# A change to a kernel

A Trainium2 kernel in raw Bass for eight cores. Each change is traced through the code before it is run; then its result is given, and at the end why.

## The reference

~~~python
import jax, jax.numpy as jnp
from jax import lax
D_MODEL = 2048
BATCH = 4
SEQ = 2048
DEPTH = 1
DEC_BATCH = 128
DEC_SEQ = 4
PAST_LEN = 16384
MIX_WIDTH = D_MODEL
C_CONV = MIX_WIDTH // 2
C_POOL = MIX_WIDTH - C_CONV
CONV_HEADS = 8
CONV_HEAD_DIM = C_CONV // CONV_HEADS
CONV_WIDTH = 31
POOL_WINDOWS = (2, 4, 8, 16)
N_POOL_GROUPS = len(POOL_WINDOWS)
POOL_GROUP = C_POOL // N_POOL_GROUPS
MAX_WINDOW = max(POOL_WINDOWS)
D_FF = 4 * D_MODEL
N_META = 16
EPS = 1e-6
def rmsnorm(x, g):
    xf = x.astype(jnp.float32)
    y = xf * lax.rsqrt(jnp.mean(xf * xf, axis=-1, keepdims=True) + EPS)
    return (y * g.astype(jnp.float32)).astype(x.dtype)
def head_layernorm(u, g, b):
    n, t, c = u.shape
    uf = u.astype(jnp.float32).reshape(n, t, CONV_HEADS, CONV_HEAD_DIM)
    mu = jnp.mean(uf, axis=-1, keepdims=True)
    var = jnp.mean(jnp.square(uf - mu), axis=-1, keepdims=True)
    y = ((uf - mu) * lax.rsqrt(var + EPS)).reshape(n, t, c)
    return (y * g.astype(jnp.float32) + b.astype(jnp.float32)).astype(u.dtype)
def depthwise_causal_conv(u_full, w_dw, b_dw):
    c = u_full.shape[-1]
    y = lax.conv_general_dilated(
        u_full, w_dw[:, None, :].astype(u_full.dtype), window_strides=(1,), padding='VALID',
        dimension_numbers=('NWC', 'WIO', 'NWC'), feature_group_count=c)
    return y + b_dw.astype(y.dtype)
def multiscale_pool(hist, xb, pos0, w_pool, pool_scale):
    L = hist.shape[1]
    T = xb.shape[1]
    z = jnp.concatenate([hist, xb], axis=1).astype(jnp.float32)
    csum = jnp.concatenate([jnp.zeros_like(z[:, :1]), jnp.cumsum(z, axis=1)], axis=1)
    pos = jnp.arange(T, dtype=jnp.float32) + pos0
    xf = xb.astype(jnp.float32)
    outs = []
    for gi, w in enumerate(POOL_WINDOWS):
        sl = slice(gi * POOL_GROUP, (gi + 1) * POOL_GROUP)
        s = csum[:, L + 1:L + 1 + T, sl] - csum[:, L + 1 - w:L + 1 - w + T, sl]
        cnt = jnp.minimum(jnp.float32(w), pos + 1.0)
        d = s / cnt[None, :, None] - xf[..., sl]
        outs.append(jnp.einsum('btc,cd->btd', d, w_pool[gi].astype(jnp.float32)))
    y = jnp.concatenate(outs, axis=-1) * pool_scale.astype(jnp.float32)
    return y.astype(xb.dtype)
def mixer(h, conv_hist, pool_hist, pos0, w_in, w_dw, b_dw, ln_g, ln_b, w_pool, pool_scale, w_out):
    proj = jnp.einsum('btd,de->bte', h, w_in)
    a = proj[..., :C_CONV]
    gate = proj[..., C_CONV:2 * C_CONV]
    xb = proj[..., 2 * C_CONV:]
    u = a * jax.nn.sigmoid(gate)
    u_full = jnp.concatenate([conv_hist.astype(u.dtype), u], axis=1)
    c = depthwise_causal_conv(u_full, w_dw, b_dw)
    c = jax.nn.silu(head_layernorm(c, ln_g, ln_b))
    p = multiscale_pool(pool_hist.astype(xb.dtype), xb, pos0, w_pool, pool_scale)
    y = jnp.einsum('bte,ed->btd', jnp.concatenate([c, p], axis=-1), w_out)
    new_conv = u_full[:, -(CONV_WIDTH - 1):]
    new_pool = jnp.concatenate([pool_hist.astype(xb.dtype), xb], axis=1)[:, -(MAX_WINDOW - 1):]
    return y, new_conv, new_pool
def sq_relu_mlp(h, w_up, w_down):
    a = jax.nn.relu(jnp.einsum('btd,df->btf', h, w_up))
    return jnp.einsum('btf,fd->btd', a * a, w_down)
def setup_inputs(seed: int = 0) -> dict:
    key = jax.random.key(seed)
    ks = jax.random.split(key, 20)
    f32 = jnp.float32
    n = lambda k, s, sc: jax.random.normal(k, s, f32) * sc
    return {
        "x_prompt": n(ks[0], (BATCH, SEQ, D_MODEL), 1.0),
        "x_sample": n(ks[1], (DEC_BATCH, DEC_SEQ, D_MODEL), 1.0),
        "state_conv": n(ks[2], (DEPTH, DEC_BATCH, CONV_WIDTH - 1, C_CONV), 0.5),
        "state_pool": n(ks[3], (DEPTH, DEC_BATCH, MAX_WINDOW - 1, C_POOL), 1.0),
        "meta_tokens": n(ks[4], (N_META, D_MODEL), 1.0),
        "norm_mix_g": 1.0 + n(ks[5], (DEPTH, D_MODEL), 0.02),
        "w_in": n(ks[6], (DEPTH, D_MODEL, 2 * C_CONV + C_POOL), D_MODEL ** -0.5),
        "w_dw": n(ks[7], (DEPTH, CONV_WIDTH, C_CONV), CONV_WIDTH ** -0.5),
        "b_dw": n(ks[8], (DEPTH, C_CONV), 0.02),
        "conv_ln_g": 1.0 + n(ks[9], (DEPTH, C_CONV), 0.02),
        "conv_ln_b": n(ks[10], (DEPTH, C_CONV), 0.02),
        "w_pool": n(ks[11], (DEPTH, N_POOL_GROUPS, POOL_GROUP, POOL_GROUP), POOL_GROUP ** -0.5),
        "pool_scale": 1.0 + n(ks[12], (DEPTH, C_POOL), 0.1),
        "w_out": n(ks[13], (DEPTH, C_CONV + C_POOL, D_MODEL), (C_CONV + C_POOL) ** -0.5),
        "norm_ffn_g": 1.0 + n(ks[14], (DEPTH, D_MODEL), 0.02),
        "w_up": n(ks[15], (DEPTH, D_MODEL, D_FF), D_MODEL ** -0.5),
        "w_down": n(ks[16], (DEPTH, D_FF, D_MODEL), D_FF ** -0.5),
        "final_norm_g": 1.0 + n(ks[17], (D_MODEL,), 0.02),
    }
def reference(x_prompt, x_sample, state_conv, state_pool, meta_tokens, norm_mix_g, w_in, w_dw, b_dw,
              conv_ln_g, conv_ln_b, w_pool, pool_scale, w_out, norm_ffn_g, w_up, w_down, final_norm_g):
    meta = jnp.broadcast_to(meta_tokens.astype(x_prompt.dtype)[None], (x_prompt.shape[0], N_META, D_MODEL))
    xp = jnp.concatenate([meta, x_prompt], axis=1)
    xs = x_sample
    nb = xp.shape[0]
    zero_conv = jnp.zeros((nb, CONV_WIDTH - 1, C_CONV), xp.dtype)
    zero_pool = jnp.zeros((nb, MAX_WINDOW - 1, C_POOL), xp.dtype)
    conv_p, pool_p, conv_s, pool_s = [], [], [], []
    for l in range(DEPTH):
        wl = (w_in[l], w_dw[l], b_dw[l], conv_ln_g[l], conv_ln_b[l], w_pool[l], pool_scale[l], w_out[l])
        yp, cp, pp = mixer(rmsnorm(xp, norm_mix_g[l]), zero_conv, zero_pool, 0, *wl)
        xp = xp + yp
        xp = xp + sq_relu_mlp(rmsnorm(xp, norm_ffn_g[l]), w_up[l], w_down[l])
        ys, cs, ps = mixer(rmsnorm(xs, norm_mix_g[l]), state_conv[l], state_pool[l], PAST_LEN, *wl)
        xs = xs + ys
        xs = xs + sq_relu_mlp(rmsnorm(xs, norm_ffn_g[l]), w_up[l], w_down[l])
        conv_p.append(cp); pool_p.append(pp); conv_s.append(cs); pool_s.append(ps)
    y_prompt = rmsnorm(xp, final_norm_g)[:, N_META:]
    y_sample = rmsnorm(xs, final_norm_g)
    new_conv_prompt = jnp.stack(conv_p, axis=0)
    new_pool_prompt = jnp.stack(pool_p, axis=0)
    new_conv_sample = jnp.stack(conv_s, axis=0)
    new_pool_sample = jnp.stack(pool_s, axis=0)
    return (y_prompt, y_sample, new_conv_prompt, new_pool_prompt, new_conv_sample, new_pool_sample)
~~~

## The kernel

This version passes the check below. Parts that the changes do not touch are left out, as marked.

~~~python
import contextlib
import numpy as np
import concourse.bass as bass
import concourse.mybir as mybir
from concourse.bass_utils import run_bass_kernel_spmd
F32 = mybir.dt.float32
BF16 = mybir.dt.bfloat16
AF = mybir.ActivationFunctionType
ALU = mybir.AluOpType
D = 2048
NPR = 1024
NH = 30
NS = 64
NSEQ = 16
PC = NH + NPR
NCOL = PC + NS
NTOK = NPR + NS
CC = 1024
DFF = 8192
EPS = 1e-6
WINDOWS = (2, 4, 8, 16)
UW = 1608
RW = 1600
XW = PC + NSEQ * 19
NR = 9
ARENA_BYTES = 212800
def bc(ap, dims):
    return bass.AP(ap.tensor, ap.offset, [list(ap.ap[0])] + [list(d) for d in dims])
TB = [(0, 512), (512, 512), (1024, 94)]
TBK = [(0, 512), (512, 512), (1024, 64)]
NG, GF = 4, 16
CA, CB0, CC0 = (448, 640), (0, 320), (320, 128)
PASS_A = [(960, 128), (448, 512)]
ROWS_C = [(0, 4), (4, 4), (8, 4), (12, 3), (15, 1)]
NLATE = 7
def up_blocks(g, f):
    return (1, 2, 0) if (g, f) == (NG - 1, GF - 1) else (0, 1, 2)
FIRST = [("g", 0), ("g", 1), ("a", 0), ("a", 1)]
MAIN = [("g", 2), ("x", 6), ("cv", 0), ("a", 2), ("ln", 0), ("g", 3), ("cv", 1), ("a", 3), ("ln", 1), ("x", 5), ("cv", 2),
# ... lines 40 to 42 left out
CHUNKS = FIRST + [("x", 7)] + [it for it in MAIN if it[0] in "gax"]
ROW = {"a": 0, "g": CC, "x": 2 * CC}
GATE_FIRST = [(0, 0), (0, 2), (0, 1), (1, 0), (1, 2), (1, 1)]
GATE_ORDER = GATE_FIRST + [(j, tb) for j in range(2, 8) for tb in range(3)]
JOIN, SUM0, SUM2 = 5, 1, 7
def build():
    nc = bass.Bass("TRN2", target_bir_lowering=False)
    dr = lambda n, s, k="ExternalInput": nc.dram_tensor(n, s, F32, kind=k).ap()
    xs0_d = dr("xs0", [8, 128, 1024])
    xs1_d = dr("xs1", [8, 128, 1024])
    xs2_d = dr("xs2", [128, 16 * 94])
    xr_d = dr("xr", [4, 128, 4 * NTOK])
    wq_d = dr("w_first", [4, 128, D])
# ... lines 56 to 73 left out
    with contextlib.ExitStack() as st:
        arena = st.enter_context(nc.sbuf_tensor("arena", [128, ARENA_BYTES // 4], F32))
        psum = st.enter_context(nc.psum_tensor("psum", [128, 8, 512], F32))
        sem = lambda n: st.enter_context(nc.semaphore(n))
        def view(off, dtype, nelem):
            nb = nelem * (4 if dtype == F32 else 2)
            assert off % 4 == 0 and nb % 4 == 0 and off + nb <= ARENA_BYTES, (off, nb)
            v = arena[:, off // 4:(off + nb) // 4]
            return v if dtype == F32 else v.bitcast(dtype)
        cur = [0]
        def alloc(nbytes):
            o = cur[0]
            cur[0] += (nbytes + 31) // 32 * 32
            return o
# ... lines 88 to 92 left out
        o_ring = alloc(NR * 4096)
# ... lines 94 to 107 left out
        GV = view(o_gv, F32, 48).rearrange("p (k c) -> p k c", k=3)
        PRM = view(o_prm, F32, 32).rearrange("p (j k) -> p j k", j=8)
        TAP = view(o_tap, F32, 256).rearrange("p (j k) -> p j k", j=8)
        I32 = view(o_i32, F32, 32)
        EPSC = view(o_eps, F32, 1)
        WP = view(o_wp, BF16, 2048).rearrange("p (g k d) -> p g k d", g=4, k=2)
        RSB = view(o_rs, F32, NCOL)
        UFP = view(o_ufp, F32, 752).rearrange("p (j t) -> p j t", j=8)
        XFP = view(o_xfp, F32, 752).rearrange("p (j t) -> p j t", j=8)
        RING = [view(o_ring + s * 4096, BF16, D) for s in range(NR)]
        WQ = view(o_ring, BF16, 4 * D).rearrange("p (n q e) -> p n q e", n=4, q=4)
        W16 = [r.rearrange("p (c e) -> p c e", c=16) for r in RING]
        WL = [view(o_ht + i * 4096, BF16, D) for i in range(NLATE)]
        WL16 = [r.rearrange("p (c e) -> p c e", c=16) for r in WL]
        HT = view(o_ht, BF16, 16 * NCOL).rearrange("p (c t) -> p c t", c=16)
        H2T = view(o_ht, BF16, 16 * NTOK).rearrange("p (c t) -> p c t", c=16)
        HC = view(o_hc, BF16, 16 * NTOK).rearrange("p (c t) -> p c t", c=16)
        AT = view(o_hc, BF16, 16 * NTOK).rearrange("p (c t) -> p c t", c=16)
        XS0 = view(o_hc, F32, 16 * 512).rearrange("p (c t) -> p c t", c=16)
        XS1 = view(o_p, F32, 16 * 512).rearrange("p (c t) -> p c t", c=16)
        XS2 = view(o_z, F32, 16 * 94).rearrange("p (c t) -> p c t", c=16)
        SQP = [view(o_z + 6016 + s * 4096, F32, 1024) for s in range(2)]
        SQ2 = view(o_z + 6016 + 8192, F32, 16 * 94)
        ACCP = [view(o_z + 20224 + s * 4096, F32, 1024) for s in range(2)]
        ACC2 = view(o_z + 28416, F32, 94)
        AF2 = [view(o_hc + s * NCOL * 4, F32, NCOL) for s in range(2)]
        XB = [view(o_p + s * XW * 4, F32, XW) for s in range(2)]
        SAB = [view(o_p + (2 + s) * XW * 4, F32, XW) for s in range(2)]
        PD = [view(o_p + 4 * XW * 4 + s * XW * 2, BF16, XW) for s in range(4)]
        U = [view(o_u + s * UW * 2, BF16, UW) for s in range(3)]
        R0 = [view(o_z + q * RW * 2, BF16, RW) for q in range(4)]
        R1 = [view(o_hc + 6 * NTOK * 2 + q * RW * 2, BF16, RW) for q in range(4)]
        RBUF = [R1 if j in (1, 3, 5) else R0 for j in range(8)]
        RPREV = (None, None, 0, 1, 2, 3, 4, 6)
        RSEM = [int(j in (1, 3, 5)) for j in range(8)]
        RNUM = (1, 1, 2, 2, 3, 3, 4, 5)
        C32 = [view(o_c32 + s * NTOK * 4, F32, NTOK) for s in range(2)]
        V = view(o_v, F32, NTOK)
        CB = view(o_cb, BF16, NTOK)
        CSQ = view(o_cb + NTOK * 2, BF16, NTOK)
        WT = [view(o_wt + s * 2048, BF16, 1024).rearrange("p (q k m) -> p q k m", q=4, k=8) for s in range(2)]
        SIG = [view(o_sig + s * NCOL * 4, F32, NCOL) for s in range(2)]
        X1 = [view(o_p + d * NTOK * 4, F32, NTOK) for d in range(8)] + [view(o_z + d * NTOK * 4, F32, NTOK) for d in range(8)]
        X1Q = [view(o_p, F32, 4 * NTOK), view(o_p + 16 * NTOK, F32, 4 * NTOK), view(o_z, F32, 4 * NTOK), view(o_z + 16 * NTOK, F32, 4 * NTOK)]
        RR = [view(o_z + 8 * NTOK * 4 + s * 2048, F32, 512) for s in range(3)]
        SQL = [view(o_z + 8 * NTOK * 4 + s * 2560, F32, 640) for s in range(2)]
        ACC = view(o_z + 8 * NTOK * 4 + 3 * 2048, F32, NTOK)
        ACC4 = ACC[:, 512:1024]
        def bank(b, n=512):
            return psum[:, b, 0:n]
# ... lines 158 to 160 left out
        OPEN_UNITS, LATER = 15, (4, 5, 6, 0, 7, 3, 1, 2)
        def unit(name, engine, b=None, reads=1):
            n = len(reader_of)
            if b is None:
                b = LATER[(n - OPEN_UNITS) % 8]
            units[name] = n
            count[engine] += reads
            reader_of.append((engine, count[engine]))
            RANK[name] = count[engine]
            BANK[name], PREV[name] = b, last_in[b]
            last_in[b] = reader_of[-1]
# ... lines 172 to 183 left out
        for tb, b in enumerate((3, 1, 2)):
# ... lines 185 to 198 left out
        WO_ORDER = [(d, tb) for d in range(14) for tb in range(3)] + [(d, tb) for tb in range(3) for d in (14, 15)]
        for d, tb in WO_ORDER:
# ... lines 201 to 223 left out
        def done(name):
            return units[name] + 1
        LAST = [max(done((kind, j, tb)) for tb in range(3)) for kind, j in CHUNKS]
        LAST += [done(("wo", d, 2)) for d in range(16)]
        for g in range(NG):
            LAST += [done(("up", g, f, up_blocks(g, f)[2])) for f in range(GF)]
            if g < NG - 1:
                LAST += [done(("dn", g, d, 2)) for d in range(16)]
        BLK_WO, BLK_UP = 24, 40
        HTD, SQN, ACN = {}, {}, {}
        for tb in range(2):
            for p in range(8):
                late = 9 if tb else p >= 5
                HTD[(tb, p)] = SQN[(tb, p)] = p + 1 + late
                ACN[(tb, p)] = p + (11 if tb else 4 * (p >= 4))
        SQN[2], ACN[2] = 6, 7
        GI = {jt: n + 1 for n, jt in enumerate(GATE_ORDER)}
        RSI = {}
        for k in range(3):
# ... lines 243 to 246 left out
        s_unit = sem("unit_done")
        s_read = {"act": sem("act_read_bank"), "dve": sem("dve_read_bank")}
        s_w = [sem("w_in%d" % i) for i in range(NR)]
        s_wl = [sem("w_late_in%d" % i) for i in range(NLATE)]
        s_wq = [sem("w_first_in%d" % i) for i in range(4)]
        s_x0 = [sem("x0_in%d" % i) for i in range(8)]
        s_x1 = [sem("x1_in%d" % i) for i in range(8)]
        s_x2 = sem("x2_in")
# ... lines 255 to 260 left out
        s_sq, s_acc = sem("square"), sem("sum_step")
        s_hta, s_htd = sem("ht_act"), sem("ht_dve")
# ... lines 263 to 271 left out
        def sync_program():
            eng = nc.sync
            eng.dma_start(out=GV, in_=gv_d.rearrange("p (k c) -> p k c", k=3)).then_inc(s_gv, 16)
            for i in range(8):
                eng.dma_start(out=XS0[:, 2 * i:2 * i + 2, :], in_=xs0_d[i].rearrange("p (c t) -> p c t", c=2)).then_inc(s_x0[i], 16)
                if i == 3:
                    eng.dma_start(out=XS2, in_=xs2_d.rearrange("p (c t) -> p c t", c=16)).then_inc(s_x2, 16)
                    eng.wait_ge(s_wq[0], 16)
            eng.wait_ge(s_wq[2], 16)
            for i in range(8):
                eng.dma_start(out=XS1[:, 2 * i:2 * i + 2, :], in_=xs1_d[i].rearrange("p (c t) -> p c t", c=2)).then_inc(s_x1[i], 16)
            eng.dma_start(out=PRM, in_=prm_d.rearrange("p (j k) -> p j k", j=8)).then_inc(s_par, 16)
            eng.dma_start(out=TAP, in_=tap_d.rearrange("p (j k) -> p j k", j=8)).then_inc(s_par, 16)
            eng.dma_start(out=I32, in_=i32_d).then_inc(s_par, 16)
            def load_xhist(k):
                if k == 0:
                    eng.wait_ge(s_acc, ACN[(1, 7)])
                    eng.wait_ge(s_hta, 16)
                if k >= 2:
                    eng.wait_ge(s_pool, k - 1)
                eng.dma_start(out=XB[k % 2][:, PC:XW], in_=xph_d[7 - k]).then_inc(s_xh[k % 2], 16)
            def load_r(j):
                eng.wait_ge(s_read["dve"], max(RANK[("a", j, tb)] for tb in range(3)))
                eng.wait_ge(s_u, j + 1)
                if RPREV[j] is not None:
                    eng.wait_ge(s_unit, done(("cv", RPREV[j], 2)))
                for q in range(4):
                    eng.dma_start(out=RBUF[j][q], in_=bc(U[j % 3][32 * q:32 * q + 32, :], [[2, 4], [1, RW]])).then_inc(s_r[RSEM[j]], 16)
# ... lines 300 to 337 left out
        def gpsimd_program():
            eng = nc.gpsimd
            def load_w(b):
                if b < BLK_WO:
                    src = win_d[b - 4]
                elif b < BLK_UP:
                    src = wout_d[b - BLK_WO]
                else:
                    g, i = divmod(b - BLK_UP, 32)
                    src = wup_d[16 * g + i] if i < 16 else wdn_d[16 * g + i - 16]
                if b >= NR:
                    eng.wait_ge(s_unit, LAST[b - NR])
                eng.dma_start(out=RING[b % NR], in_=src).then_inc(s_w[b % NR], 16)
            def load_hist(j):
                if j >= 3:
                    eng.wait_ge(s_r[RSEM[j - 3]], 64 * RNUM[j - 3])
                eng.dma_start(out=U[j % 3][:, PC:PC + NSEQ * 34], in_=uch_d[j]).then_inc(s_hist[j % 3], 16)
            def sig_times_rs(j, tb):
                c0, n = TB[tb]
                eng.wait_ge(s_sig, GI[(j, tb)])
                eng.tensor_tensor(out=SIG[j % 2][:, c0:c0 + n], in0=SIG[j % 2][:, c0:c0 + n], in1=RSB[:, c0:c0 + n], op=ALU.mult
                                  ).then_inc(s_sgr, 1)
            for q in range(4):
                eng.dma_start(out=WQ[:, :, q, :], in_=wq_d[q].rearrange("p (n e) -> p n e", n=4)).then_inc(s_wq[q], 16)
            eng.memset(onesf, 1.0).then_inc(s_const, 1)
            eng.memset(onesb, 1.0 / 128.0).then_inc(s_const, 1)
            eng.memset(EPSC, EPS).then_inc(s_const, 1)
# ... lines 365 to 393 left out
        def tensor_program():
            eng = nc.tensor
            def begin(name):
                if PREV[name]:
                    engine, rank = PREV[name]
                    eng.wait_ge(s_read[engine], rank)
                return BANK[name]
            def weights(b):
                eng.wait_ge(s_w[b % NR], 16 * (b // NR + (b % NR >= 4)))
                return b % NR
            def proj(name, slot, tb):
                c0, n = TB[tb]
                b = begin(name)
                for c in range(16):
                    ins = eng.matmul(bank(b, n), W16[slot][:, c, :], HT[:, c, c0:c0 + n], start=(c == 0), stop=(c == 15))
                ins.then_inc(s_unit, 1)
            def sum_squares(k, tb, src, steps):
                c0, n = (TBK if k else TB)[tb]
                b = begin(("ss", k, tb))
                eng.wait_ge(s_acc, steps)
                eng.matmul(bank(b, n), onesf, src[:, c0:c0 + n], start=True, stop=True).then_inc(s_unit, 1)
            def sum_pairs(tb):
                b = begin(("ss", 0, tb))
                eng.wait_ge(s_acc, ACN[(tb, 7)])
                eng.matmul(bank(b), onesf, ACCP[tb][:, 0:512], start=True, stop=False)
                eng.matmul(bank(b), onesf, ACCP[tb][:, 512:1024], start=False, stop=True).then_inc(s_unit, 1)
            def scaled(tb, c):
                if c % 2 == 0:
                    eng.wait_ge(s_hta, 8 * tb + c // 2 + 1)
                else:
                    eng.wait_ge(s_htd, HTD[(tb, c // 2)])
            eng.wait_ge(s_const, 6)
            for c in range(16):
                if c % 4 == 0:
                    eng.wait_ge(s_wq[c // 4], 16)
                scaled(0, c)
                for n, (kind, j) in enumerate(FIRST):
                    b = begin((kind, j, 0))
                    ins = eng.matmul(bank(b), W16[n][:, c, :], HT[:, c, 0:512], start=(c == 0), stop=(c == 15))
                    if c == 15:
                        ins.then_inc(s_unit, 1)
            for c in range(16):
                scaled(1, c)
                for n, (kind, j) in enumerate(FIRST):
                    if n == 3 and c < JOIN:
                        continue
                    b = begin((kind, j, 1)) if c == (JOIN if n == 3 else 0) else BANK[(kind, j, 1)]
                    for k in range(JOIN + 1) if n == 3 and c == JOIN else (c,):
                        ins = eng.matmul(bank(b), W16[n][:, k, :], HT[:, k, 512:1024], start=(k == 0), stop=(k == 15))
                    if c == 15:
                        ins.then_inc(s_unit, 1)
                if c == SUM0:
                    sum_pairs(0)
                if c == SUM2:
                    b = begin(("ss", 0, 2))
                    eng.wait_ge(s_acc, ACN[2])
                    eng.matmul(bank(b, 94), onesf, ACC2, start=True, stop=True).then_inc(s_unit, 1)
                    b = begin("four")
                    for n in range(4):
                        for k in range(16):
                            ins = eng.matmul(bank(b)[:, 94 * n:94 * n + 94], W16[n][:, k, :], HT[:, k, 1024:NCOL], start=(k == 0),
                                             stop=(k == 15))
                    ins.then_inc(s_unit, 1)
            slot = weights(4)
            b = begin(("x", 7, 0))
            for c in range(16):
                ins = eng.matmul(bank(b), W16[slot][:, c, :], HT[:, c, 0:512], start=(c == 0), stop=(c == 15))
                if c == 7:
                    sum_pairs(1)
            ins.then_inc(s_unit, 1)
            proj(("x", 7, 1), slot, 1)
            proj(("x", 7, 2), slot, 2)
            def conv(j):
                eng.wait_ge(s_wt, j + 1)
                eng.wait_ge(s_r[RSEM[j]], 64 * RNUM[j])
                for tb, (c0, n) in enumerate(TBK):
                    b = begin(("cv", j, tb))
                    for k in range(8):
                        o = c0 + 8 * (k // 2) + k % 2
                        for q in range(4):
# ... lines 474 to 479 left out
                            ins = eng.matmul(dst, WT[j % 2][:, q, k, :], rhs, start=(k == 0), stop=(k == 7))
                    ins.then_inc(s_unit, 1)
            def layer_norm(j):
                eng.wait_ge(s_cb, 6 * j + 6)
                for tb, (c0, n) in enumerate(TBK):
                    b = begin(("mu", j, tb))
                    eng.matmul(bank(b, n), onesb, CB[:, c0:c0 + n], start=True, stop=True).then_inc(s_unit, 1)
                    b = begin(("e2", j, tb))
                    eng.matmul(bank(b, n), onesb, CSQ[:, c0:c0 + n], start=True, stop=True).then_inc(s_unit, 1)
            def pool_mm(gi):
                eng.wait_ge(s_wp, 16)
                eng.wait_ge(s_pool, 8 - 2 * gi)
                for tb, (c0, n) in enumerate(TBK):
                    for oc in range(2):
                        b = begin(("pm", gi, oc, tb))
                        for kc in range(2):
# ... lines 496 to 501 left out
                            ins = eng.matmul(out, WP[:, gi, kc, oc * 128:(oc + 1) * 128], rhs, start=(kc == 0), stop=(kc == 1))
                        ins.then_inc(s_unit, 1)
            def out_part(d, tb, slot, chunks, first, last):
                c0, n = TBK[tb]
                b = begin(("wo", d, tb)) if first else BANK[("wo", d, tb)]
                for c in chunks:
                    ins = eng.matmul(bank(b, n), W16[slot][:, c, :], HC[:, c, c0:c0 + n], start=(first and c == chunks[0]),
                                     stop=(last and c == chunks[-1]))
                if last:
                    ins.then_inc(s_unit, 1)
            most = [0, 1, 2, 3, 4, 5, 6] + list(range(10, 16))
            n = 5
# ... lines 514 to 562 left out
            def last_block(d):
                i = d - (16 - NLATE)
                if i < 0:
                    return W16[weights(BLK_UP + 32 * (NG - 1) + 16 + d)]
                eng.wait_ge(s_wl[i], 16)
                return WL16[i]
            def last_down(out, wd, c0, n):
                for f in range(16):
                    ins = eng.matmul(out, wd[:, f, :], AT[:, f, c0:c0 + n], start=(f == 0), stop=(f == 15))
                return ins
            def last_squares(k, c0, n, steps):
                b = begin(("ss", 2, k))
                eng.wait_ge(s_acc, steps)
                eng.matmul(bank(b, n), onesf, ACC[:, c0:c0 + n], start=True, stop=True).then_inc(s_unit, 1)
# ... lines 577 to 592 left out
            def rows_c(q):
                d0, nd = ROWS_C[q]
                b = begin(("dc", q))
                for i in range(nd):
                    ins = last_down(bank(b)[:, n * i:n * i + n], last_block(d0 + i), c0, n)
                    if q == 0 and i == 1:
                        last_squares(0, *CB0, ACC_B)
                ins.then_inc(s_unit, 1)
# ... lines 601 to 605 left out
            for i in range(4):
                eng.matmul(bank(b, n), onesf, ACC4[:, n * i:n * i + n], start=(i == 0), stop=False)
            eng.wait_ge(s_sq, SQ_LAST[("c", 3)])
            for i in range(3):
                eng.matmul(bank(b, n), onesf, SQL[1][:, n * i:n * i + n], start=False, stop=False)
            eng.wait_ge(s_sq, SQ_LAST[("c", 4)])
            eng.matmul(bank(b, n), onesf, SQL[0][:, 0:n], start=False, stop=True).then_inc(s_unit, 1)
        ACC_STEP, SQ_STEP = {}, {}
        na, ns = 18, 17
        for d, tb in WO_ORDER:
# ... lines 616 to 620 left out
        SQ_LAST, ACC_LAST = {}, {}
# ... lines 622 to 628 left out
        ACC_A, ACC_B, ACC_C = ACC_LAST[("a", 15)], ACC_LAST[("b", 15)], ACC_LAST[("c", 2)]
        def scalar_program():
            eng = nc.scalar
            def got(name):
                eng.wait_ge(s_unit, done(name))
                return BANK[name]
            def rsqrt_row(k, tb):
                c0, n = (TBK if k else TB)[tb]
                i = RSI[(k, tb)]
                b = got(("ss", k, tb))
                eng.activation(out=RSB[:, c0:c0 + n], in_=bank(b, n), func=AF.Ln, scale=1.0 / D, bias=EPSC).then_inc(s_read["act"], 1)
                eng.wait_ge(s_read["act"], RANK[("ss", k, tb)])
                eng.activation(out=RSB[:, c0:c0 + n], in_=RSB[:, c0:c0 + n], func=AF.Exp, scale=-0.5).then_inc(s_rs, 1)
            def prepare(tb, p):
                src = (XS0, XS1)[tb]
                eng.wait_ge((s_x0, s_x1)[tb][p], 16)
                eng.activation(out=HT[:, 2 * p, 512 * tb:512 * tb + 512], in_=src[:, 2 * p, :], func=AF.Identity,
                               scale=GV[:, 0, 2 * p:2 * p + 1]).then_inc(s_hta, 1)
                if p >= 3:
                    eng.wait_ge(s_acc, ACN[(tb, p - 2)])
                elif p >= 1 and tb == 1:
                    eng.wait_ge(s_acc, ACN[(0, 7)])
                dst = SQP[p % 2] if p else ACCP[tb]
                eng.activation(out=dst, in_=src[:, 2 * p:2 * p + 2, :].rearrange("p c t -> p (c t)"), func=AF.Square
                               ).then_inc(s_sq, 1)
            def sigmoid(j, tb):
                c0, n = TB[tb]
                eng.wait_ge(s_read["dve"], RANK[("g", j, tb)])
                eng.activation(out=SIG[j % 2][:, c0:c0 + n], in_=SIG[j % 2][:, c0:c0 + n], func=AF.Sigmoid).then_inc(s_sig, 1)
            tables = lambda name: eng.preload_act_table_set(name)
            LOGEXP, SIGM = "natural_log_exp_and_others", "sigmoid_and_others"
            tables(LOGEXP)
            eng.wait_ge(s_gv, 16)
            eng.wait_ge(s_const, 3)
            for p in range(8):
                prepare(0, p)
                if p == 4:
                    eng.wait_ge(s_x2, 16)
                    eng.activation(out=SQ2.rearrange("p (c t) -> p c t", c=16), in_=XS2, func=AF.Square).then_inc(s_sq, 1)
            for p in range(8):
                prepare(1, p)
                if p == 1:
                    rsqrt_row(0, 0)
                if p == 5:
                    rsqrt_row(0, 2)
            rsqrt_row(0, 1)
            tables(SIGM)
# ... lines 676 to 678 left out
            def conv_out(j):
                bias = PRM[:, j, 0:1]
                if j >= 2:
                    eng.wait_ge(s_ct, j - 1)
                if j >= 1:
                    eng.wait_ge(s_unit, done(("e2", j - 1, 2)))
                for tb, (c0, n) in enumerate(TBK):
                    b = got(("cv", j, tb))
                    eng.activation(out=CB[:, c0:c0 + n], in_=bank(b, n), func=AF.Identity, bias=bias).then_inc(s_cb, 1)
                    eng.activation(out=CSQ[:, c0:c0 + n], in_=bank(b, n), func=AF.Square, bias=bias).then_inc(s_cb, 1)
                    eng.activation(out=C32[j % 2][:, c0:c0 + n], in_=bank(b, n), func=AF.Identity, bias=bias
                                   ).then_inc(s_read["act"], 1)
            def norm_stats(j):
                if j >= 1:
                    eng.wait_ge(s_ct, j)
                for tb, (c0, n) in enumerate(TBK):
                    b = got(("mu", j, tb))
                    eng.activation(out=V[:, c0:c0 + n], in_=bank(b, n), func=AF.Square).then_inc(s_m2, 1)
                tables(LOGEXP)
                eng.wait_ge(s_read["dve"], RANK[("e2", j, 2)])
                eng.activation(out=V, in_=V, func=AF.Ln, bias=EPSC).then_inc(s_lv, 1)
                eng.wait_ge(s_lv, j + 1)
                eng.activation(out=V, in_=V, func=AF.Exp, scale=-0.5).then_inc(s_rstd, 1)
                tables(SIGM)
            def silu_gate(j):
                eng.wait_ge(s_z, j + 1)
                eng.activation(out=V, in_=C32[j % 2], func=AF.Sigmoid, bias=PRM[:, j, 2:3]).then_inc(s_sg, 1)
            due = None
            for kind, j in MAIN:
# ... lines 708 to 728 left out
            def square(k, d, tb):
                c0, n = TBK[tb]
                i = SQ_STEP[(k, d, tb)]
                if d == 0:
                    dst = ACC[:, c0:c0 + n]
                else:
                    dst = RR[i % 3][:, 0:n]
                    if i > 20:
                        eng.wait_ge(s_acc, ACC_BEFORE[i - 3])
                eng.activation(out=dst, in_=X1[d][:, c0:c0 + n], func=AF.Square).then_inc(s_sq, 1)
            ACC_BEFORE = {i: ACC_STEP[key] for key, i in SQ_STEP.items()}
# ... lines 740 to 754 left out
            def last_rsqrt(k, c0, n):
                b = got(("ss", 2, k))
                eng.activation(out=RSB[:, c0:c0 + n], in_=bank(b, n), func=AF.Ln, scale=1.0 / D, bias=EPSC).then_inc(s_read["act"], 1)
                eng.wait_ge(s_read["act"], RANK[("ss", 2, k)])
                eng.activation(out=RSB[:, c0:c0 + n], in_=RSB[:, c0:c0 + n], func=AF.Exp, scale=-0.5).then_inc(s_rs, 1)
            def last_square(k, i, src, dst):
                if i >= 3:
                    eng.wait_ge(s_acc, ACC_LAST[(k, i - 2)])
                eng.activation(out=dst, in_=src, func=AF.Square).then_inc(s_sq, 1)
            eng.wait_ge(s_at, 192)
            for d in range(16):
# ... lines 766 to 778 left out
            def times_g(d0, nd):
                for d in range(d0, d0 + nd):
                    eng.activation(out=X1[d][:, c0:c0 + n], in_=X1[d][:, c0:c0 + n], func=AF.Identity, scale=GV[:, 2, d:d + 1]
                                   ).then_inc(s_yg, 1)
            for q, (d0, nd) in enumerate(ROWS_C):
# ... lines 784 to 789 left out
                if q < 3:
                    eng.wait_ge(s_sq, SQ_LAST[("c", q)])
                    times_g(d0, nd)
            last_rsqrt(3, c0, n)
            eng.wait_ge(s_sq, SQ_LAST[("c", 4)])
            times_g(12, 4)
        def vector_program():
            eng = nc.vector
            def got(name):
                eng.wait_ge(s_unit, done(name))
                return BANK[name]
            acc_n = [0]
            def add_square(dst, src, i):
                eng.wait_ge(s_sq, i)
                if acc_n[0]:
                    eng.wait_ge(s_acc, acc_n[0])
                eng.tensor_tensor(out=dst, in0=dst, in1=src, op=ALU.add).then_inc(s_acc, 1)
                acc_n[0] += 1
            def prepare(tb, p):
                src = (XS0, XS1)[tb]
                eng.wait_ge((s_x0, s_x1)[tb][p], 16)
                eng.tensor_scalar(out=HT[:, 2 * p + 1, 512 * tb:512 * tb + 512], in0=src[:, 2 * p + 1, :],
                                  scalar1=GV[:, 0, 2 * p + 1:2 * p + 2], scalar2=None, op0=ALU.mult).then_inc(s_htd, 1)
                for i in ([p - 1] if p >= 2 else []) + ([7] if p == 7 else []):
                    add_square(ACCP[tb], SQP[i % 2], SQN[(tb, i)])
            def prepare_last():
                eng.wait_ge(s_x2, 16)
                eng.tensor_tensor(out=HT[:, :, 1024:NCOL], in0=XS2, in1=bc(GV[:, 0, :], [[1, 16], [0, 94]]), op=ALU.mult
                                  ).then_inc(s_htd, 1)
                for h in (8, 4, 2, 1):
                    eng.wait_ge(s_sq, SQN[2])
                    eng.wait_ge(s_acc, acc_n[0])
                    dst = SQ2[:, 0:94 * h] if h > 1 else ACC2
                    eng.tensor_tensor(out=dst, in0=SQ2[:, 0:94 * h], in1=SQ2[:, 94 * h:188 * h], op=ALU.add).then_inc(s_acc, 1)
                    acc_n[0] += 1
            def columns(name, n):
                off = 94 * FIRST.index(name[:2]) if name[:2] in FIRST and name[2] == 2 else 0
                return psum[:, got(name), off:off + n]
            def gate(j, tb):
                c0, n = TB[tb]
                src = columns(("g", j, tb), n)
                eng.wait_ge(s_rs, RSI[(0, tb)])
                if j in (2, 3):
                    eng.wait_ge(s_gl, 3 * (j - 1))
                elif j >= 4:
                    eng.wait_ge(s_read["dve"], RANK[("a", j - 2, tb)])
                eng.tensor_tensor(out=SIG[j % 2][:, c0:c0 + n], in0=src, in1=RSB[:, c0:c0 + n], op=ALU.mult
                                  ).then_inc(s_read["dve"], 1)
            def scale_a(j, tb):
                c0, n = TB[tb]
                src = columns(("a", j, tb), n)
                eng.wait_ge(s_rs, RSI[(0, tb)])
                eng.tensor_tensor(out=AF2[j][:, c0:c0 + n], in0=src, in1=RSB[:, c0:c0 + n], op=ALU.mult).then_inc(s_read["dve"], 1)
            def first_glu(j):
                for i, tb in enumerate((0, 2, 1)):
                    c0, n = TB[tb]
                    eng.wait_ge(s_sig, GI[(j, tb)])
                    eng.wait_ge(s_read["dve"], RANK[("a", j, tb)])
                    dst = U[j][:, c0:c0 + n] if tb < 2 else UFP[:, j, :]
                    eng.tensor_tensor(out=dst, in0=AF2[j][:, c0:c0 + n], in1=SIG[j][:, c0:c0 + n], op=ALU.mult).then_inc(s_gl, 1)
                eng.wait_ge(s_gl, 3 * j + 2)
                eng.tensor_copy(U[j][:, 1024:PC], UFP[:, j, 0:30])
                eng.wait_ge(s_hist[j], 16)
                eng.tensor_copy(bc(U[j][:, PC + 30:], [[34, NSEQ], [1, 4]]),
                                UFP[:, j, 30:94].rearrange("p (s t) -> p s t", s=NSEQ)).then_inc(s_u, 1)
# ... lines 855 to 871 left out
            def pool_in(j, tb):
                c0, n = TB[tb]
                k = 7 - j
                b = got(("x", j, tb))
                if k >= 2:
                    eng.wait_ge(s_pool, k - 1)
                if tb < 2:
                    eng.tensor_tensor(out=XB[k % 2][:, c0:c0 + n], in0=bank(b, n), in1=RSB[:, c0:c0 + n], op=ALU.mult
                                      ).then_inc(s_read["dve"], 1)
                else:
                    eng.tensor_tensor(out=XFP[:, j, :], in0=bank(b, 94), in1=RSB[:, 1024:NCOL], op=ALU.mult
                                      ).then_inc(s_read["dve"], 1)
                    eng.wait_ge(s_read["dve"], RANK[("x", j, 2)])
                    eng.tensor_copy(XB[k % 2][:, 1024:PC], XFP[:, j, 0:30])
                    eng.wait_ge(s_xh[k % 2], 16 * (k // 2 + 1))
                    eng.tensor_copy(bc(XB[k % 2][:, PC + 15:], [[19, NSEQ], [1, 4]]),
                                    XFP[:, j, 30:94].rearrange("p (s t) -> p s t", s=NSEQ)).then_inc(s_xb, 1)
# ... lines 889 to 910 left out
            def taps(j):
                if j >= 2:
                    eng.wait_ge(s_unit, done(("cv", j - 2, 2)))
                eng.tensor_tensor(out=WT[j % 2].rearrange("p q k m -> p (q k) m"), in0=bc(I32, [[0, 32], [1, 32]]),
                                  in1=bc(TAP[:, j, :], [[1, 32], [0, 32]]), op=ALU.mult).then_inc(s_wt, 1)
            def centre(j):
                for tb, (c0, n) in enumerate(TBK):
                    be = got(("e2", j, tb))
                    bm = BANK[("mu", j, tb)]
                    eng.wait_ge(s_m2, 3 * j + tb + 1)
                    eng.wait_ge(s_read["act"], RANK[("cv", j, tb)])
                    eng.tensor_tensor(out=C32[j % 2][:, c0:c0 + n], in0=C32[j % 2][:, c0:c0 + n], in1=bank(bm, n), op=ALU.subtract
                                      ).then_inc(s_read["dve"], 1)
                    eng.tensor_tensor(out=V[:, c0:c0 + n], in0=bank(be, n), in1=V[:, c0:c0 + n], op=ALU.subtract
                                      ).then_inc(s_read["dve"], 1)
            def normalise(j):
                eng.wait_ge(s_rstd, j + 1)
                eng.wait_ge(s_read["dve"], RANK[("e2", j, 2)])
                eng.scalar_tensor_tensor(out=C32[j % 2], in0=C32[j % 2], scalar=PRM[:, j, 1:2], in1=V, op0=ALU.mult, op1=ALU.mult
                                         ).then_inc(s_z, 1)
            def silu(j):
                eng.wait_ge(s_sg, j + 1)
                eng.scalar_tensor_tensor(out=HC[:, j, :], in0=C32[j % 2], scalar=PRM[:, j, 2:3], in1=V, op0=ALU.add, op1=ALU.mult
                                         ).then_inc(s_ct, 1)
            eng.wait_ge(s_gv, 16)
            for p in range(8):
                prepare(0, p)
                if p == 4:
                    prepare_last()
            for p in range(8):
                prepare(1, p)
                if p == 1:
                    gate(0, 0)
                    gate(1, 0)
                if p == 2:
                    scale_a(0, 0)
                if p == 3:
                    scale_a(1, 0)
                if p == 6:
                    for step in (gate, scale_a):
                        for j in range(2):
                            step(j, 2)
            for step in (gate, scale_a):
                for j in range(2):
                    step(j, 1)
            first_glu(0)
            pool_in(7, 0)
            first_glu(1)
# ... lines 959 to 983 left out
            def mix_add(name, d, tb):
                c0, n = TBK[tb]
                b = got(name)
                eng.tensor_tensor(out=X1[d][:, c0:c0 + n], in0=bank(b, n), in1=X1[d][:, c0:c0 + n], op=ALU.add
                                  ).then_inc(s_read["dve"], 1)
            def take_square(k, d, tb):
                c0, n = TBK[tb]
                if d > 0:
                    i = SQ_STEP[(k, d, tb)]
                    add_square(ACC[:, c0:c0 + n], RR[i % 3][:, 0:n], i)
# ... lines 994 to 1017 left out
            def last_add(name, d, c0, n):
                b = got(name)
                eng.tensor_tensor(out=X1[d][:, c0:c0 + n], in0=bank(b, n), in1=X1[d][:, c0:c0 + n], op=ALU.add
                                  ).then_inc(s_read["dve"], 1)
            def scale_out(d, c0, n, rs, name):
                eng.wait_ge(s_rs, rs)
                eng.wait_ge(s_sq, SQ_LAST[name])
                eng.scalar_tensor_tensor(out=X1[d][:, c0:c0 + n], in0=X1[d][:, c0:c0 + n], scalar=GV[:, 2, d:d + 1],
                                         in1=RSB[:, c0:c0 + n], op0=ALU.mult, op1=ALU.mult).then_inc(s_y, 1)
# ... lines 1027 to 1068 left out
_NC_CACHE = {}
def kernel(x_prompt, x_sample, state_conv, state_pool, meta_tokens, norm_mix_g, w_in, w_dw, b_dw,
# ... lines 1071 to 1082 left out
    win = cols(f(w_in)[0], 128)
    win = win[[ROW[kind] // 128 + j for kind, j in CHUNKS]]
    wq = f(win[0:4].reshape(4, 128, 4, 512).transpose(2, 1, 0, 3).reshape(4, 128, D))
    win = f(win[4:])
    wout = f(cols(f(w_out)[0], 128))
    wup = f(cols(f(w_up)[0], 128))
    wdn = f(f(w_down)[0].reshape(4, 16, 128, 16, 128).transpose(0, 3, 2, 1, 4).reshape(64, 128, D))
# ... lines 1090 to 1099 left out
        part = lambda a, k: f(a.reshape(16 // k, k, 128, a.shape[2]).transpose(0, 2, 1, 3).reshape(16 // k, 128, k * a.shape[2]))
# ... lines 1101 to 1139 left out
~~~

## The check

Each version is built for the chip and then run in the instruction-level simulator with its race detector on. The run must end, and the outputs must be finite and agree with the reference within bounds. A version can fail by a data race, a semaphore race, a deadlock, NaN or inf, wrong values, a read of memory that it has not written, or a refusal by the build. The simulator fills memory that was never written with NaN and refuses most reads of bytes that still belong to an earlier tile.

## Change 1, to the kernel above

~~~diff
--- before.py
+++ after.py
@@ -44,7 +44,7 @@
 ROW = {"a": 0, "g": CC, "x": 2 * CC}
 GATE_FIRST = [(0, 0), (0, 2), (0, 1), (1, 0), (1, 2), (1, 1)]
 GATE_ORDER = GATE_FIRST + [(j, tb) for j in range(2, 8) for tb in range(3)]
-JOIN, SUM0, SUM2 = 5, 1, 7
+JOIN, SUM0, SUM2 = 5, 1, 11
 def build():
     nc = bass.Bass("TRN2", target_bir_lowering=False)
     dr = lambda n, s, k="ExternalInput": nc.dram_tensor(n, s, F32, kind=k).ap()
@@ -115,7 +115,12 @@
         UFP = view(o_ufp, F32, 752).rearrange("p (j t) -> p j t", j=8)
         XFP = view(o_xfp, F32, 752).rearrange("p (j t) -> p j t", j=8)
         RING = [view(o_ring + s * 4096, BF16, D) for s in range(NR)]
-        WQ = view(o_ring, BF16, 4 * D).rearrange("p (n q e) -> p n q e", n=4, q=4)
+        WQ = [r.rearrange("p (n c e) -> p n c e", n=4, c=4) for r in RING[0:3]]
+        WQ += [RING[3][:, 1024 * h:1024 * h + 1024].rearrange("p (n c e) -> p n c e", n=4, c=2) for h in range(2)]
+        WFIRST = [(c // 4, c % 4) if c < 12 else (3 + (c - 12) // 2, c % 2) for c in range(16)]
+        def first_weights(n, c):
+            part, k = WFIRST[c]
+            return WQ[part][:, n, k, :]
         W16 = [r.rearrange("p (c e) -> p c e", c=16) for r in RING]
         WL = [view(o_ht + i * 4096, BF16, D) for i in range(NLATE)]
         WL16 = [r.rearrange("p (c e) -> p c e", c=16) for r in WL]
@@ -224,6 +229,7 @@
         def done(name):
             return units[name] + 1
         LAST = [max(done((kind, j, tb)) for tb in range(3)) for kind, j in CHUNKS]
+        LAST[0:4] = [max(LAST[0:4])] * 4
         LAST += [done(("wo", d, 2)) for d in range(16)]
         for g in range(NG):
             LAST += [done(("up", g, f, up_blocks(g, f)[2])) for f in range(GF)]
@@ -231,12 +237,12 @@
                 LAST += [done(("dn", g, d, 2)) for d in range(16)]
         BLK_WO, BLK_UP = 24, 40
         HTD, SQN, ACN = {}, {}, {}
-        for tb in range(2):
-            for p in range(8):
-                late = 9 if tb else p >= 5
-                HTD[(tb, p)] = SQN[(tb, p)] = p + 1 + late
-                ACN[(tb, p)] = p + (11 if tb else 4 * (p >= 4))
-        SQN[2], ACN[2] = 6, 7
+        for p in range(8):
+            HTD[(0, p)], SQN[(0, p)], ACN[(0, p)] = p + 1, p + 1, p
+            HTD[(1, p)] = p + 9 + (p >= 3)
+            SQN[(1, p)] = p + 9 + (p >= 4)
+            ACN[(1, p)] = p + 7 + 4 * (p >= 4)
+        HTD[2], SQN[2], ACN[2] = 12, 13, 14
         GI = {jt: n + 1 for n, jt in enumerate(GATE_ORDER)}
         RSI = {}
         for k in range(3):
@@ -248,7 +254,7 @@
         s_read = {"act": sem("act_read_bank"), "dve": sem("dve_read_bank")}
         s_w = [sem("w_in%d" % i) for i in range(NR)]
         s_wl = [sem("w_late_in%d" % i) for i in range(NLATE)]
-        s_wq = [sem("w_first_in%d" % i) for i in range(4)]
+        s_wq = [sem("w_first_in%d" % i) for i in range(5)]
         s_x0 = [sem("x0_in%d" % i) for i in range(8)]
         s_x1 = [sem("x1_in%d" % i) for i in range(8)]
         s_x2 = sem("x2_in")
@@ -274,12 +280,11 @@
             eng.dma_start(out=GV, in_=gv_d.rearrange("p (k c) -> p k c", k=3)).then_inc(s_gv, 16)
             for i in range(8):
                 eng.dma_start(out=XS0[:, 2 * i:2 * i + 2, :], in_=xs0_d[i].rearrange("p (c t) -> p c t", c=2)).then_inc(s_x0[i], 16)
-                if i == 3:
-                    eng.dma_start(out=XS2, in_=xs2_d.rearrange("p (c t) -> p c t", c=16)).then_inc(s_x2, 16)
-                    eng.wait_ge(s_wq[0], 16)
             eng.wait_ge(s_wq[2], 16)
             for i in range(8):
                 eng.dma_start(out=XS1[:, 2 * i:2 * i + 2, :], in_=xs1_d[i].rearrange("p (c t) -> p c t", c=2)).then_inc(s_x1[i], 16)
+                if i == 1:
+                    eng.dma_start(out=XS2, in_=xs2_d.rearrange("p (c t) -> p c t", c=16)).then_inc(s_x2, 16)
             eng.dma_start(out=PRM, in_=prm_d.rearrange("p (j k) -> p j k", j=8)).then_inc(s_par, 16)
             eng.dma_start(out=TAP, in_=tap_d.rearrange("p (j k) -> p j k", j=8)).then_inc(s_par, 16)
             eng.dma_start(out=I32, in_=i32_d).then_inc(s_par, 16)
@@ -346,7 +351,7 @@
                     g, i = divmod(b - BLK_UP, 32)
                     src = wup_d[16 * g + i] if i < 16 else wdn_d[16 * g + i - 16]
                 if b >= NR:
-                    eng.wait_ge(s_unit, LAST[b - NR])
+                    eng.wait_ge(s_unit, LAST[b - (6 if b < BLK_UP else NR)])
                 eng.dma_start(out=RING[b % NR], in_=src).then_inc(s_w[b % NR], 16)
             def load_hist(j):
                 if j >= 3:
@@ -357,8 +362,10 @@
                 eng.wait_ge(s_sig, GI[(j, tb)])
                 eng.tensor_tensor(out=SIG[j % 2][:, c0:c0 + n], in0=SIG[j % 2][:, c0:c0 + n], in1=RSB[:, c0:c0 + n], op=ALU.mult
                                   ).then_inc(s_sgr, 1)
-            for q in range(4):
-                eng.dma_start(out=WQ[:, :, q, :], in_=wq_d[q].rearrange("p (n e) -> p n e", n=4)).then_inc(s_wq[q], 16)
+            for q in range(5):
+                dst = RING[q] if q < 3 else RING[3][:, 1024 * (q - 3):1024 * (q - 2)]
+                src = wq_d[q] if q < 3 else wq_d[3, :, 1024 * (q - 3):1024 * (q - 2)]
+                eng.dma_start(out=dst, in_=src).then_inc(s_wq[q], 16)
             eng.memset(onesf, 1.0).then_inc(s_const, 1)
             eng.memset(onesb, 1.0 / 128.0).then_inc(s_const, 1)
             eng.memset(EPSC, EPS).then_inc(s_const, 1)
@@ -424,12 +431,12 @@
                     eng.wait_ge(s_htd, HTD[(tb, c // 2)])
             eng.wait_ge(s_const, 6)
             for c in range(16):
-                if c % 4 == 0:
-                    eng.wait_ge(s_wq[c // 4], 16)
+                if WFIRST[c][1] == 0:
+                    eng.wait_ge(s_wq[WFIRST[c][0]], 16)
                 scaled(0, c)
                 for n, (kind, j) in enumerate(FIRST):
                     b = begin((kind, j, 0))
-                    ins = eng.matmul(bank(b), W16[n][:, c, :], HT[:, c, 0:512], start=(c == 0), stop=(c == 15))
+                    ins = eng.matmul(bank(b), first_weights(n, c), HT[:, c, 0:512], start=(c == 0), stop=(c == 15))
                     if c == 15:
                         ins.then_inc(s_unit, 1)
             for c in range(16):
@@ -439,7 +446,7 @@
                         continue
                     b = begin((kind, j, 1)) if c == (JOIN if n == 3 else 0) else BANK[(kind, j, 1)]
                     for k in range(JOIN + 1) if n == 3 and c == JOIN else (c,):
-                        ins = eng.matmul(bank(b), W16[n][:, k, :], HT[:, k, 512:1024], start=(k == 0), stop=(k == 15))
+                        ins = eng.matmul(bank(b), first_weights(n, k), HT[:, k, 512:1024], start=(k == 0), stop=(k == 15))
                     if c == 15:
                         ins.then_inc(s_unit, 1)
                 if c == SUM0:
@@ -448,10 +455,11 @@
                     b = begin(("ss", 0, 2))
                     eng.wait_ge(s_acc, ACN[2])
                     eng.matmul(bank(b, 94), onesf, ACC2, start=True, stop=True).then_inc(s_unit, 1)
+                    eng.wait_ge(s_htd, HTD[2])
                     b = begin("four")
                     for n in range(4):
                         for k in range(16):
-                            ins = eng.matmul(bank(b)[:, 94 * n:94 * n + 94], W16[n][:, k, :], HT[:, k, 1024:NCOL], start=(k == 0),
+                            ins = eng.matmul(bank(b)[:, 94 * n:94 * n + 94], first_weights(n, k), HT[:, k, 1024:NCOL], start=(k == 0),
                                              stop=(k == 15))
                     ins.then_inc(s_unit, 1)
             slot = weights(4)
@@ -662,14 +670,14 @@
             eng.wait_ge(s_const, 3)
             for p in range(8):
                 prepare(0, p)
-                if p == 4:
-                    eng.wait_ge(s_x2, 16)
-                    eng.activation(out=SQ2.rearrange("p (c t) -> p c t", c=16), in_=XS2, func=AF.Square).then_inc(s_sq, 1)
             for p in range(8):
                 prepare(1, p)
                 if p == 1:
                     rsqrt_row(0, 0)
-                if p == 5:
+                if p == 3:
+                    eng.wait_ge(s_x2, 16)
+                    eng.activation(out=SQ2.rearrange("p (c t) -> p c t", c=16), in_=XS2, func=AF.Square).then_inc(s_sq, 1)
+                if p == 6:
                     rsqrt_row(0, 2)
             rsqrt_row(0, 1)
             tables(SIGM)
@@ -812,10 +820,11 @@
                                   scalar1=GV[:, 0, 2 * p + 1:2 * p + 2], scalar2=None, op0=ALU.mult).then_inc(s_htd, 1)
                 for i in ([p - 1] if p >= 2 else []) + ([7] if p == 7 else []):
                     add_square(ACCP[tb], SQP[i % 2], SQN[(tb, i)])
-            def prepare_last():
+            def scale_last():
                 eng.wait_ge(s_x2, 16)
                 eng.tensor_tensor(out=HT[:, :, 1024:NCOL], in0=XS2, in1=bc(GV[:, 0, :], [[1, 16], [0, 94]]), op=ALU.mult
                                   ).then_inc(s_htd, 1)
+            def sum_last():
                 for h in (8, 4, 2, 1):
                     eng.wait_ge(s_sq, SQN[2])
                     eng.wait_ge(s_acc, acc_n[0])
@@ -935,24 +944,23 @@
             eng.wait_ge(s_gv, 16)
             for p in range(8):
                 prepare(0, p)
-                if p == 4:
-                    prepare_last()
             for p in range(8):
                 prepare(1, p)
                 if p == 1:
                     gate(0, 0)
                     gate(1, 0)
                 if p == 2:
+                    scale_last()
+                if p == 3:
                     scale_a(0, 0)
-                if p == 3:
+                if p == 4:
+                    sum_last()
+                if p == 5:
                     scale_a(1, 0)
-                if p == 6:
-                    for step in (gate, scale_a):
-                        for j in range(2):
-                            step(j, 2)
-            for step in (gate, scale_a):
-                for j in range(2):
-                    step(j, 1)
+            for tb in (2, 1):
+                for step in (gate, scale_a):
+                    for j in range(2):
+                        step(j, tb)
             first_glu(0)
             pool_in(7, 0)
             first_glu(1)
@@ -1083,6 +1091,7 @@
     win = cols(f(w_in)[0], 128)
     win = win[[ROW[kind] // 128 + j for kind, j in CHUNKS]]
     wq = f(win[0:4].reshape(4, 128, 4, 512).transpose(2, 1, 0, 3).reshape(4, 128, D))
+    wq[3] = wq[3].reshape(128, 4, 2, 256).transpose(0, 2, 1, 3).reshape(128, D)
     win = f(win[4:])
     wout = f(cols(f(w_out)[0], 128))
     wup = f(cols(f(w_up)[0], 128))
~~~

### Trace

1. The diff, in order.
 - SUM2 goes 7 → 11: the point in the tb 1 loop where `("ss",0,2)` and `"four"` issue.
 - `WQ` becomes five views over RING[0..3]; `WFIRST` and `first_weights` are new.
 - `LAST[0:4]` all become their maximum.
 - HTD, SQN and ACN are renumbered; HTD[2] is new.
 - `s_wq` has five semaphores.
 - The sync queue drops the `s_wq[0]` wait and loads XS2 after XS1 piece 1.
 - `load_w` waits on `LAST[b-6]` for 9 ≤ b < 40.
 - The first weights arrive in five DMAs.
 - PE reads `first_weights` and waits HTD[2].
 - ACT squares XS2 after p == 3 of tb 1, and `rsqrt_row(0,2)` moves to p == 6.
 - DVE splits `prepare_last` and moves the gates and scale_a.
 - The host permutes `wq[3]`.

2. Weight layout. The host gives `wq[q]` as [p, n, 512], with 512 = 4 chunks × 128. RING[0] viewed "(n c e)" with n=4, c=4 gives e=128, which matches. For q=3, `reshape(128,4,2,256).transpose(0,2,1,3)` yields [p, half, n, 2 chunks × 128], so each half is 1024 contiguous elements in (n, c, e) order. WQ[3] and WQ[4] view RING[3] halves 0..1023 and 1024..2047 as n=4, c=2, e=128. WFIRST: c=0 → (0,0), c=11 → (2,3), c=12 → (3,0), c=13 → (3,1), c=14 → (4,0), c=15 → (4,1). Every (n, c) reaches its own 128 columns. In the host assignment the last reshape follows a transpose and therefore copies, so source and target do not alias; `wq` itself results from a transposed reshape. `f` is defined in left-out lines.

3. Weight waits. PE waits when `WFIRST[c][1] == 0`: c = 0, 4, 8, 12, 14, on s_wq[0..4] ≥ 16, one DMA each. All five parts are therefore ordered before the tb 1 loop and `"four"`. The DMAs are issued from GpSimd, and the DMA page of the Trainium skill ties casting fp32 to bf16 to that path. Each destination is a contiguous run within 128 partitions.

4. s_htd on DVE. tb 0 gives 1..8. tb 1 p=0,1,2 give 9, 10, 11; `scale_last` after p == 2 gives 12; p=3 gives 13; p=7 gives 17. The table has HTD(1,2)=11, HTD[2]=12, HTD(1,3)=13, HTD(1,7)=17. Equal throughout. `"four"` at c=11 waits 12, and `scaled(1,11)` has already waited HTD(1,5)=15.

5. s_sq on ACT. tb 0 gives 1..8; tb 1 p=0..3 give 9..12; the XS2 square gives 13; p=4 gives 14; p=7 gives 17. SQN(1,3)=12, SQN[2]=13, SQN(1,4)=14, SQN(1,7)=17. The later code starts from ns = 17, which holds.

6. s_acc on DVE. tb 0: square 1 is added at p=2, and squares 6 and 7 at p=7, seven steps, so ACN(0,7)=7. tb 1: p=2, 3, 4 give 8, 9, 10; `sum_last` gives 11..14; p=5 gives 15, p=6 gives 16, p=7 gives 17 and 18. ACN(1,1)=8, (1,3)=10, [2]=14, (1,4)=15, (1,7)=18. The base na = 18 still agrees. SQP reuse: ACT p=3 of tb 1 writes SQP[1] after s_acc ≥ 8, the add that read square 1; p=6 writes SQP[0] after 15, the add of square 4. Both readers are done.

7. Is there a cycle between ACT, DVE and PE?
 - ACT p=1 waits ss(0,0), which PE issues at c=1 and which needs only p=0 of tb 1 and s_acc 7.
 - DVE gates (0,0) and (1,0) then run.
 - ACT's XS2 square precedes p=4, so `sum_last` after DVE p=4 gets 13.
 - ACT p=6 waits s_acc 15, from DVE p=5, which needs square 14 from ACT p=4.
 - ACT then waits ss(0,2), issued by PE at c=11. That needs HTD(1,5), s_hta 14 for c=10, and s_acc 14. All exist before ACT p=6 ends.
 - DVE p=7 needs squares 6 and 7, which follow `rsqrt_row(0,2)`; PE does not need them to reach c=11.
 No cycle appears.

8. Could later scale_a calls starve a bank? At c=5 `("a",1,1)` begins. Four tb 0 banks, ss(0,0) and three tb 1 banks are in use, so its previous reader is among the tb 0 reads or ss(0,0). The latest is scale_a(1,0) after DVE p=5, and DVE needs nothing from PE past ss(0,0) and the tb 0 units to get there. `"four"` is now read by DVE after p=7, before the tb 1 reads. `("x",7,0)` may wait on those reads; they need rs(0,2) and `"four"`, both before it. rs(0,1) needs sum_pairs(1) inside x7's first block, after its `begin`. A PREV among the tb 1 reads would cycle; those bank numbers are left out, but the registered order does not change.

9. Do the registered ranks still match? DVE reads g0, g1, a0, a1 of tb 0, then the four tb 2 columns, then tb 1. That is the earlier order. ACT reads ss 0, 2, 1 as before. PE's completion order also holds with SUM2=11, since tb 1 units increment only at c=15. s_unit counts therefore keep their meaning.

10. Memory lifetimes. XS2 (o_z, 6016 bytes) arrives later. ACT and DVE both wait s_x2, and SQP starts at 6016, past it. R0 over it waits for DVE's `("a",0,1)` read, which follows `scale_last` and, through rs(0,1) and s_acc 18, the ACT square. AF2 overlaps XS0: scale_a(0,0) waits rs(0,0), which needs s_acc 7 and so every tb 0 square; its unit needs every tb 0 HT column, so all XS0 readers have finished. XB over XS1 keeps s_acc 18 and s_hta 16.

11. Ring reuse. Slot b % 9 formerly held block b-9, and the new wait is on block b-6. For b=9, `LAST[3]` is the maximum over the four first chunks, needed because every slot 0..3 holds parts of all four. For b=10, 11 and 12, LAST[4], [5], [6] come after x7 or later, hence after the first group. For b=13, LAST[7] ≥ LAST[4]. For b=39, LAST[33] is wo 9 against the required wo 6. For b=40 the wait returns to LAST[31]. The bound is never weaker than b-9, so nothing is overwritten early. `weights(b)` counts still match, since the number of s_w increments per slot is unchanged.

12. Can the stronger wait hang? PE needs block b only after b-1, and block b waits for b-6, six earlier. For wo, b=30 waits `("wo",0,2)`, with 24..29 loadable after chunks 18..23; wo 14 and 15 interleave but need only 38 and 39, which wait wo 8 and 9. On PE alone there is no cycle. GpSimd also runs `sig_times_rs` on the same queue; if a load waiting for b-6 precedes a sigmoid product that chunk b-6 needs through its banks, it would hang. That interleaving is in left-out lines (365 to 393) and cannot be settled here.

13. Weighing. Counts, layouts, lifetimes and ranks agree everywhere they are printed. The riskiest new access is PE's reading of RING[0..3] through `first_weights` while those slots await reload; the b-6 wait closes it. The remaining risk is a hang from GpSimd's queue order at the b-6 wait, with no printed line showing it. The forecast is a pass.

Verdict before the run: it passes the check (chance of passing: 77 in 100).

### Result

The version passed the check. It also gave the right result on a Trainium2 chip.

## Why change 1 passed

A near version gave wrong values:

~~~text
output 0 (4, 2048, 2048): relative error 1.202e-01 (under 2e-2 is asked for); farthest at (2, 1828, 1482): 2.44813871383667 for 1.6955451965332031
output 1 (128, 4, 2048): relative error 3.821e-02 (under 2e-2 is asked for); farthest at (60, 3, 948): -1.1145713329315186 for -0.8585211038589478
output 2 (1, 4, 30, 1024): relative error 3.237e-01 (under 2e-2 is asked for); farthest at (0, 0, 7, 200): -0.3310631513595581 for -2.285433053970337
output 3 (1, 4, 15, 1024): relative error 2.357e-03 (under 2e-2 is asked for); farthest at (0, 1, 12, 419): 0.28309720754623413 for 0.2727135121822357
[cut]
~~~

From that version to this one:

~~~diff
--- before.py
+++ after.py
@@ -1092,4 +1092,5 @@
     win = win[[ROW[kind] // 128 + j for kind, j in CHUNKS]]
     wq = f(win[0:4].reshape(4, 128, 4, 512).transpose(2, 1, 0, 3).reshape(4, 128, D))
+    wq[3] = wq[3].reshape(128, 4, 2, 256).transpose(0, 2, 1, 3).reshape(128, D)
     win = f(win[4:])
     wout = f(cols(f(w_out)[0], 128))
~~~

The case is decided by a rule in the code: PE's view of slot 3 must match the order in which the host packs `wq[3]`. WQ[3] and WQ[4] read each 1024-element half as `"p (n c e) -> p n c e", n=4, c=2`, so a half must hold two chunks of all four units. The first packing gives each unit 512 contiguous elements, that is four chunks. `wq[3] = wq[3].reshape(128, 4, 2, 256).transpose(0, 2, 1, 3).reshape(128, D)` makes the two agree.

The near version lacks only that line. There half 0 holds chunks 12 to 15 of units 0 and 1, and half 1 those of units 2 and 3. Read as n=4, c=2, only unit 0 at chunks 12 and 13 and unit 3 at chunks 14 and 15 are right: 4 of 16 blocks. The rest are finite weights of other units or chunks, so g0, g1, a0 and a1 come out wrong.

The message fits. Output 2, the new conv state, is off by 3.237e-01, farthest at channel 200, which belongs to j = 1. Output 3, the new pool state, is 2.357e-03 and within bounds: its x chunks come from `win[4:]`, which that line does not touch. Outputs 0 and 1 inherit the conv error.

The trace in hindsight. The forecast was right. Step 2 decided it: it multiplied out the host permutation of `wq[3]` against the two half views, and the near version broke at that place. Step 13 ranked the ring reload as the riskiest access instead; step 11 closes that one. Step 7 has one false statement: only square 7 follows `rsqrt_row(0, 2)`, because ACT runs `prepare(1, 6)`, which makes square 6, before the `if p == 6:` call. Its conclusion stands, since PE needs neither square to reach c=11.

Steps 8 and 12 rested on left-out lines: the bank numbers behind `PREV`, and where GpSimd's loads stand among its `sig_times_rs` products. The check and the chip run both ended with right values, so neither doubt is a hang in this version. Step 2 also left `f` unseen, and the right values settle that packing.

To carry over. When a weight load is split into smaller DMAs and the views that read it change, multiply out the host packing against each view, block by block, for every part whose split differs from the rest.
